# A change to a kernel

A Trainium2 kernel in raw Bass. Each change is traced through the code before it is run; then its result is given, and at the end why.

## The inputs

From the reference program:

~~~python
D_MODEL = 1024
BATCH = 1
SEQ = 256
DEPTH = 2
GRID_W = 64
CTX_LEN = 256
EPS = 1e-6
N_MOD = 6
MLA_HEADS = 4
Q_LORA = 256
KV_LORA = 128
QK_NOPE = 64
QK_ROPE = 32
V_HEAD = 64
MLA_WIDTH = MLA_HEADS * V_HEAD
MLA_SCALE = (QK_NOPE + QK_ROPE) ** -0.5
ROPE_THETA = 10000.0
Q_BLOCK = 128
SC_WIDTH = 256
SC_KERNEL = 3
SSD_HEADS = 8
SSD_HEAD_DIM = 64
SSD_WIDTH = SSD_HEADS * SSD_HEAD_DIM
SSD_GROUPS = 2
SSD_STATE = 64
SSD_CONV = 3
SSD_CHUNK = 128
SSD_GN = SSD_GROUPS * SSD_STATE
SSD_XBC = SSD_WIDTH + 2 * SSD_GN
D_MIX = MLA_WIDTH + SC_WIDTH + SSD_WIDTH
IN_MLA = Q_LORA + KV_LORA + QK_ROPE
IN_SC = 3 * SC_WIDTH
IN_SSD = SSD_WIDTH + SSD_XBC + 2 * SSD_HEADS
D_IN = IN_MLA + IN_SC + IN_SSD
D_FF = 4 * D_MODEL
HEAD_DIM = 64
PLE_DIM = 256
BLOCK = 128
N_MIXERS = 3
LN_EPS = 1e-5
DEEPNORM_ALPHA = (2 * DEPTH) ** 0.25
DEEPNORM_BETA = (8 * DEPTH) ** -0.25
A_GROUPS = ((128, 1), (512, 4), (2048, 16))
A_HEADS = D_MODEL // HEAD_DIM
A_WIDTH = A_HEADS * HEAD_DIM
def setup_inputs(seed=0):
    out = dict(first_inputs(seed))
    for name, value in second_inputs(seed + 1).items():
        if name != "x":
            out[name + "_2"] = value
    return out
def setup_inputs(seed=0):
    import zlib
    import numpy as np
    out = dict(_drawn_inputs(seed))
    spreads = {}
    factors = {'ctx': 4.209,
     'mla_q_norm': 8.0,
     'w_uq': 3.072,
     'mla_kv_norm': 8.0,
     'ssd_conv_b': 8.0,
     'ssd_d': 30.777,
     'b_sinks_2': 8.0,
     'ssd_a_log': 7.032,
     'ssd_dt_bias': 2.987,
     'ssd_norm': 3.229}
    for name, (base, spread) in spreads.items():
        noise = np.random.default_rng([zlib.crc32(name.encode()), seed]).standard_normal(out[name].shape)
        drawn = base * np.exp(spread * noise) if base else spread * noise
        out[name] = jnp.asarray(drawn.astype(out[name].dtype))
    for name, factor in factors.items():
        out[name] = (out[name] * factor).astype(out[name].dtype)
    return out
~~~

## The kernel

This version passes the check below. Parts that the changes do not touch are left out, as marked.

~~~python
import math
import numpy as np
import concourse.bass as bass
from concourse import mybir
F32 = mybir.dt.float32
F32R = mybir.dt.float32r
ALU = mybir.AluOpType
ACT = mybir.ActivationFunctionType
AX = mybir.AxisListType
P = 128
D = 1024
KC = D // P
SEQ = 256
T = 2 * SEQ
# ... lines 15 to 17 left out
LAYERS = 2
# ... lines 19 to 21 left out
MLA_HEADS, NOPE, ROPE, VH = 4, 64, 32, 64
# ... lines 23 to 25 left out
SSD_HEADS, STATE = 8, 64
CHUNKS = T // P
# ... lines 28 to 98 left out
    def tick(self, *keys):
        self.n += 1
        Signal.newest[0] = self
        for k in keys:
            self.mine[k] = self.n
        return self.sem, 1
    def at(self, key):
        return self.counts[key] if self.counts is not None else 1
class Waits:
    def __init__(self, engine):
        self.engine, self.reached = engine, {}
    def wait_ge(self, signal, value):
        if value > self.reached.get(signal.name, 0):
            self.reached[signal.name] = value
            self.engine.wait_ge(signal.sem, value)
class Unit:
    def __init__(self, kind, loads, n, key, id, blocks, x, t=None):
        self.kind, self.loads, self.n, self.key, self.id = kind, loads, n, key, id
# ... lines 117 to 122 left out
        self.alone = False
        self.bank = None
        self.halves = None
def build(nc, A, out, counts):
    signals = {}
    def signal(name):
        signals[name] = Signal(name, nc.alloc_semaphore(name), None if counts is None else counts[name])
        return signals[name]
    def so_far():
        s = Signal.newest[0]
        return (s, s.n) if s is not None else (s_gemm, 0)
# ... lines 134 to 146 left out
    s_cs_tok = signal("cs_tok")
    s_cst = signal("cst")
# ... lines 149 to 155 stand in the diff
    s_dve_chain = signal("dve_chain")
    s_e2 = signal("e2")
    s_ecs = signal("ecs")
    s_ee = signal("ee")
# ... lines 160 to 167 left out
    s_gt = signal("gt")
# ... lines 169 to 200 left out
    s_mla_y = signal("mla_y")
    s_mod_col = signal("mod_col")
    s_mod_row = signal("mod_row")
    s_mod_t = signal("mod_t")
# ... lines 205 to 239 left out
    s_ssd_gt = signal("ssd_gt")
    s_ssd_m = signal("ssd_m")
    s_ssd_row = signal("ssd_row")
    s_ssd_sq = signal("ssd_sq")
    s_ssd_st = signal("ssd_st")
    s_ssd_sum = signal("ssd_sum")
    s_ssd_tk = signal("ssd_tk")
    s_ssd_y = signal("ssd_y")
    s_ssd_yn = signal("ssd_yn")
    s_ssd_ys = signal("ssd_ys")
    s_st = signal("st")
# ... lines 251 to 263 left out
    s_xc = signal("xc")
# ... lines 265 to 268 left out
    s_xtk = signal("xtk")
# ... lines 270 to 277 left out
    def at(name, shape, offset, dt=F32):
        return nc.alloc_sbuf_tensor_at(name, shape, dt, offset=offset).ap()
# ... lines 280 to 286 left out
    def region(start, items):
        made = []
# ... lines 289 to 300 left out
    ident = place("ident_sb", [P, P])
# ... lines 302 to 316 left out
    modT = [place(f"modT{i}", [P, 48, 2]) for i in range(LAYERS)]
# ... lines 318 to 321 left out
    pick = place("pick", [P, 2])
    mrow = [place(f"mod_row{i}", [P, 256]) for i in range(3)]
# ... lines 324 to 328 left out
    eps_c = place("eps_c", [P, 2])
    small = place("small", [P, 192])
# ... lines 331 to 343 left out
    (M0, M1, EC0, EC1, E01, E11, GT), o = region(R3, [(n, [P, T]) for n in ("M0", "M1", "EC0", "EC1", "E01", "E11")] + [("GT", [P, 2, T])])
    (CTd, E00, E10, M2, M3, EC2, EC3), o = region(o, [("CTd", [P, 2, T])] + [(n, [P, T]) for n in ("E00", "E10", "M2", "M3", "EC2", "EC3")])
    assert o <= R4
    EE, MM_, EC = [[E00, E01], [E10, E11]], [M0, M1, M2, M3], [EC0, EC1, EC2, EC3]
    XW = {(0, 0): YM[:, 4], (0, 1): YM[:, 5], (1, 0): YM[:, 6], (1, 1): YM[:, 7], (2, 0): M2, (3, 1): M3}
    (XN0, H320, XN1, H321), o = region(R5, [(n, [P, 2, T]) for n in ("XN0", "H320", "XN1", "H321")])
    (SQ0, SQ1, ACC, RS), _ = region(R5 + 2 * size([P, KC, T]), [(n, [P, T]) for n in ("SQ0", "SQ1", "ACC", "RS")])
    (ZS, XC, dtT), o = region(R5, [("ZS", [P, 4, T]), ("XC", [P, 6, T]), ("dtT", [P, T])])
    TINY = ("XR", "AB", "EX", "DN", "RD", "Z1", "Z2", "PL", "DT", "LA", "CS", "DF", "WW", "AA", "NCS")
    tiny, o = region(o, [(n, [P, 4, 16]) for n in TINY])
    XR, AB, EX, DN, RD, Z1, Z2, PL, DT, LA, CS, DF, WW, AA, NCS = tiny
    (DEC,), U0 = region(o, [("DEC", [P, 4, 8])])
    (QC, CK, KR, GC, GB, CV0, CV1), o = region(U0, [("QC", [P, 2, T]), ("CK", [P, T]), ("KR", [P, T]), ("GC", [P, 2, T]), ("GB", [P, 2, T]), ("CV0", [P, T]), ("CV1", [P, T])])
    (XP0, XP1, TP), o = region(o, [("XP0", [P, 2, 258]), ("XP1", [P, 2, 258]), ("TP", [P, 2, 2, 258])])
    (Sin, ST, XTK), o = region(U0, [("Sin", [P, 4, 512]), ("ST", [P, 4, 512]), ("XTK", [P, 4, 640])])
# ... lines 359 to 379 left out
    banks = [nc.alloc_psum_tensor(f"bank{i}", [P, 512], F32).ap() for i in range(4)]
    wide = nc.alloc_psum_tensor("bank45", [P, 1024], F32).ap()
# ... lines 382 to 388 stand in the diff
    x_in = nc.alloc_semaphore("x_in")
    vec_in = nc.alloc_semaphore("vec_in")
# ... lines 391 to 394 left out
    units, steps = [], []
    def fm(w, rows, col, n, blocks, kind, key, x, t, between=None, more=()):
# ... lines 397 to 441 left out
    def lone_mod(l, m, bank=None):
        u = without_step(mod_units, l, m, m + 1)
        u.alone, u.bank = True, bank
# ... lines 445 to 484 left out
    def one_k(k):
# ... lines 486 to 488 left out
        for kind in kinds:
# ... lines 490 to 523 left out
    def gap_units(first, second):
        u0 = without_step(*first)
        made = [lone_mod(*fill.pop(0), 3 + n) for n in range(3)]
# ... lines 527 to 556 left out
    for l in range(LAYERS):
# ... lines 558 to 562 left out
        if l > 0:
            gap_end(made)
        steps.append(("mla_proj", l))
        att = [(l, h, sg) for h in range(MLA_HEADS) for sg in ((0, 1) if l == 0 else (1,))]
        for i in range(len(att) + 3):
# ... lines 568 to 574 stand in the diff
        for c in range(CHUNKS):
# ... lines 576 to 610 stand in the diff
        for u in made:
            steps.append(("mod_col", u))
        steps.append(("mod_fuse", l, "g1"))
        steps.append(("unit", u_out))
# ... lines 615 to 620 left out
        u0, u1, made = gap_units((ff1_unit, 0, 0), (ff1_unit, 0, 1))
# ... lines 622 to 635 left out
        u0, u1, made = gap_units((kv_unit, 1), (q_unit, 1)) if l == 0 else (None, None, [])
# ... lines 637 to 644 left out
        for kind, n in zip(("att2_first", "att2_second", "att2_turn", "att2_pv"), at_units):
# ... lines 646 to 648 left out
        for kind in kinds:
# ... lines 650 to 667 left out
        for kind in ("att2_pv", "att2_turn", "att2_first", "att2_second"):
# ... lines 669 to 718 left out
    for u in units:
        u.halves_next = 2 * sum(v.id <= u.id + 1 for v in split_units) - 1
        u.halves_ahead = u.halves_next + sum(v.id == u.id + 2 for v in split_units)
        if u.halves is not None:
# ... lines 723 to 728 stand in the diff
    mla_last = {l: (l, MLA_HEADS - 1, 1) for l in range(LAYERS)}
    mod_step = {st[1].key: n for n, st in enumerate(steps) if st[0] in ("unit", "mod_mm") and st[1].kind == "mod"}
# ... lines 731 to 740 left out
    def bc(ap, shape):
        return ap.broadcast_to(shape)
    def pair_of(h):
        return (h - 3) // 2 if h >= 3 and h % 2 == 1 else None
    def t_of(l):
        return ALL if l == 0 else X
    def parts(kind, l, which=None):
# ... lines 748 to 750 left out
    def part(i, kind, l, which, k, t):
        pair, t0 = parts(kind, l, which)
# ... lines 753 to 760 left out
        kind = u.x[0]
        if kind in ("h", "y", "f"):
# ... lines 763 to 842 left out
    def _(engine):
        pe = Waits(engine)
        readers = [()] * 8
        def acquire(b, *read_by):
            for signal, key in readers[b]:
                pe.wait_ge(signal, signal.at(key))
            readers[b] = read_by
            return banks[b]
        gemm_turn = [0]
        def next_bank(tag, *read_by):
            gemm_turn[0] += 1
            bank_of[tag] = gemm_turn[0] % 3
            return acquire(gemm_turn[0] % 3, *read_by)
# ... lines 856 to 871 left out
            return nc.tensor.matmul(o, wl, xh, start=False, stop=stop, skip_group_check=shared)
        pending, open_ = [], {}
# ... lines 874 to 879 stand in the diff
            if at_bank is None:
                b = next_bank(("mod_t", key), (s_mod_t, key))
            else:
                bank_of[("mod_t", key)] = at_bank
                b = acquire(at_bank, (s_mod_t, key))
            for j in range(2):
                ins = nc.tensor.matmul(b[:, 2 * j:2 * j + 2], mrow[mod_no[key] % 3][:, j * P:(j + 1) * P], pick, start=True, stop=True)
            ins.then_inc(*s_mod_col.tick(key))
# ... lines 888 to 893 stand in the diff
                    b = acquire(u.bank, (s_mod_row, u.key))
                pe.wait_ge(s_cs, s_cs.at(0))
# ... lines 896 to 900 left out
                                               start=turn == 0, stop=turn == 1)
                ins.then_inc(*s_gemm.tick(("blk", u.id, 0)))
# ... lines 903 to 909 stand in the diff
                for half in halves:
                    s = (2 * u.sid + half) % HALF_SLOTS
                    pe.wait_ge(s_lo_ready, s_lo_ready.at(2 * u.sid + half))
                    b = next_bank((u.id, half), (s_pj, (u.key[0], 2 * u.key[1] + half)))
# ... lines 914 to 1030 left out
        def mla_att(att, i):
# ... lines 1032 to 1039 left out
            if i < len(att):
# ... lines 1041 to 1045 left out
                for j in range(2):
                    b = acquire(3 + j, (s_mla_e, (att[i], j)))
                    q0 = sg * SEQ + j * P
                    nc.tensor.matmul(b[:, 0:nk], QT[0:QK, h, q0:q0 + P], KT[0:QK, h, 0:nk], start=True, stop=True)\
                        .then_inc(*s_mla_s.tick((att[i], j)))
            if i > 2:
# ... lines 1052 to 1054 left out
                for kt in range(nt):
                    pe.wait_ge(s_mla_pt, s_mla_pt.at((att[i - 3], 1)))
                    ins = nc.tensor.matmul(b[:, 0:SEQ], VV[:, kt, (h // 2) * P:(h // 2) * P + P], PT[(i - 3) % 2][:, kt, :],
                                    start=kt == 0, stop=kt == nt - 1)
                ins.then_inc(*s_mla_o.tick(att[i - 3]))
# ... lines 1060 to 1065 left out
        def ssd_cs(l):
# ... lines 1067 to 1076 left out
                                CS[:, :, 8 * d:8 * d + 8], start=True, stop=True)
            ins.then_inc(*s_ssd_a.tick((l, "last")))
            b = acquire(7, (s_cst_lo, l))
# ... lines 1080 to 1092 stand in the diff
                b = acquire(5 + 2 * g, (s_gt, (l, g)))
                r = slice(64 * g, 64 * g + 64)
                for c in range(CHUNKS):
                    ins = nc.tensor.matmul(b[:, c * P:(c + 1) * P], XC[r, 4, c * P:(c + 1) * P], XC[r, 5, c * P:(c + 1) * P],
                                    start=True, stop=True)
                ins.then_inc(*s_ssd_gt.tick((l, g)))
        def ssd_state(l, c):
# ... lines 1100 to 1106 left out
            ins.then_inc(*s_ssd_st.tick((l, c)))
        def ssd_head(l, h):
            cc = range(CHUNKS) if l == 0 else range(2, 4)
            t0 = cc[0] * P
            n = len(cc) * P
            if h < SSD_HEADS:
                pe.wait_ge(s_sel, s_sel.at(0))
                pe.wait_ge(s_cst_lo, s_cst_lo.at(l))
                b = acquire(6, (s_ecs, (l, h)))
                rows_ = sel_r[0:48].rearrange("p a b -> p (a b)")[:, 256 * h + 64:256 * h + 192]
                nc.tensor.matmul(b[:, 0:n], rows_, CST[0:48, t0:T], start=True, stop=True).then_inc(*s_ssd_row.tick((l, h)))
                for d in (0, 1):
                    b = acquire(3 + d, (s_ee, (l, h, d)))
                    nc.tensor.matmul(b[:, 0:n], sel_r[0:48, 2 * h + d, :], CST[0:48, t0:T], start=True, stop=False)
                    nc.tensor.matmul(b[:, 0:n].rearrange("p (c t) -> p c t", t=P), ident_r, bc(tri_neg_r[:, d:d + 1, :], [P, len(cc), P]),
                                     start=False, stop=True).then_inc(*s_ssd_row.tick((l, h, d)))
            p = pair_of(h)
            if p is not None:
# ... lines 1125 to 1131 stand in the diff
                    for w, of in ((XTK, MM_), (Sin, EC)):
                        for e in (0, 1):
                            f = 64 * (2 * p + e)
                            ins = nc.tensor.matmul(b[64 * e:64 * e + 64, c * P - t0:c * P - t0 + P], w[:, c, f:f + 64], of[(2 * p + e) % 4][:, ts_],
                                                   start=w is XTK, stop=w is Sin)
                ins.then_inc(*s_ssd_y.tick((l, p)))
            if h == 7:
                ssd_total(l, 0, acquire(6, (s_inv, ("ssd", l, 0))))
# ... lines 1140 to 1145 left out
        def ssd_out(l):
# ... lines 1147 to 1269 left out
        for st in steps:
# ... lines 1271 to 1282 left out
                init()
            elif kind == "init_x":
# ... lines 1285 to 1290 stand in the diff
                norm_sum(0, "mix", *args)
            elif kind == "rows":
# ... lines 1293 to 1336 left out
    def _(engine):
# ... lines 1338 to 1353 left out
        late = []
        def run_late():
            while late:
                late.pop(0)()
                act.wait_ge(*so_far())
# ... lines 1359 to 1598 left out
        def mla_proj(l):
# ... lines 1600 to 1608 left out
            for j in range(4):
                act.wait_ge(s_mla_v, s_mla_v.at((l, j)))
                f(VV[:, j, :], banks[(7, 3, 4, 5)[j]][:, 0:256], ACT.Copy).then_inc(*s_vv.tick((l, j)))
# ... lines 1612 to 1615 left out
        def mla_att(att, i):
            if 1 < i < len(att) + 2:
                nt = 4 if att[i - 2][2] else 2
                if i >= 4:
                    act.wait_ge(s_mla_o, s_mla_o.at(att[i - 4]))
                for j in (0, 1):
                    act.wait_ge(s_mla_t, s_mla_t.at((att[i - 2], j)))
                    f(PT[i % 2][:, 0:nt, j * P:(j + 1) * P], banks[5 + j][:, 0:nt * P].rearrange("p (k q) -> p k q", q=P),
                      ACT.Copy).then_inc(*s_mla_pt.tick((att[i - 2], j)))
            if i < len(att):
                nk = T if att[i][2] else SEQ
                for j in (0, 1):
                    act.wait_ge(s_mla_mx, s_mla_mx.at((att[i], j)))
                    c = 8 * (i % 2)
                    f(PR[i % 2][j][:, 0:nk], banks[3 + j][:, 0:nk], ACT.Exp, bias=small[:, c + 2 + j:c + 3 + j], scale=MLA_SCALE,
                      accum_out=small[:, c + 4 + j:c + 5 + j]).then_inc(*s_mla_e.tick((att[i], j)))
# ... lines 1632 to 1635 left out
        def ssd_cs(l):
            act.wait_ge(s_df, s_df.at(l))
            f(WW, DF, ACT.Exp).then_inc(*s_ww.tick(l))
            for d in (0, 1):
                r = slice(64 * d, 64 * d + 64)
                ins = f(DEC[r], banks[6][r, 32 * d:32 * d + 32].rearrange("p (c h) -> p c h", c=4), ACT.Exp)
# ... lines 1642 to 1654 stand in the diff
            lo, hi = slice(0, 64), slice(64, 128)
            to = {0: ((Sin, 1, lo), (ST, 0, hi)), 1: ((ST, 1, lo), (Sin, 0, hi)), 2: ((ST, 2, lo),), 3: ((ST, 3, hi),)}[c]
            for dst, at_, r in to:
                ins = f(dst[r, at_, :], b[r, :], ACT.Copy)
            ins.then_inc(*s_st.tick((l, c)))
        def ssd_head(l, h):
            cc = range(CHUNKS) if l == 0 else range(2, 4)
            t0 = cc[0] * P
            if h < SSD_HEADS:
                act.wait_ge(s_mla_y, s_mla_y.at(mla_last[l]))
                if h >= 4:
                    act.wait_ge(s_ssd_y, s_ssd_y.at((l, (h - 4) // 2)))
                act.wait_ge(s_ssd_row, s_ssd_row.at((l, h)))
                f(EC[h % 4][:, t0:T], banks[6][:, 0:T - t0], ACT.Exp).then_inc(*s_ecs.tick((l, h)))
                act.wait_ge(s_ncs, s_ncs.at(l))
                if h >= 2:
                    act.wait_ge(s_ssd_m, s_ssd_m.at((l, h - 2)))
                for d in (0, 1):
                    act.wait_ge(s_ssd_row, s_ssd_row.at((l, h, d)))
                    for c in cc:
                        ins = f(EE[d][h % 2][:, c * P:(c + 1) * P], banks[3 + d][:, c * P - t0:c * P - t0 + P], ACT.Exp,
                                bias=NCS[:, c, 8 * d + h:8 * d + h + 1])
                    ins.then_inc(*s_ee.tick((l, h, d)))
            if h == 6:
                square_ys(l, 0)
# ... lines 1680 to 1690 stand in the diff
                y_hi(l, 5)
        def square_ys(l, j):
            t0 = t_of(l)[0]
            act.wait_ge(s_gz, s_gz.at((l, j)))
            f(SQS[:, j, t0:T], YM[:, 4 + j, t0:T], ACT.Square, scale=2 * 256 ** -0.5).then_inc(*s_ssd_sq.tick((l, j)))
        def y_hi(l, k):
            t = t_of(l)
            sl = slice(t[0], t[1])
            f(hi_part("y", l, None, k, sl), YM[:, k, sl], ACT.Copy).then_inc(*s_yh.tick((l, k)))
# ... lines 1700 to 1707 stand in the diff
                act.wait_ge(s_ssd_yn, s_ssd_yn.at((l, k - 4)))
                y_hi(l, k)
        def att2_exp(ip, part):
# ... lines 1711 to 1714 left out
            for e in (0, 1):
                neg, total = att_col(ip, 1, e, part), att_col(ip, 2, e, part)
                p_ = att_p(ip, e)
                f(p_[:, a:a + n], p_[:, a:a + n], ACT.Exp, bias=small[:, neg:neg + 1], scale=SCALE,
                  accum_out=small[:, total:total + 1]).then_inc(*s_e2.tick((ip, part, e)))
            if i == 1 and part == 1:
                sink = att_col(ip, 4)
                act.wait_ge(s_sk2, s_sk2.at(ip))
                f(small[:, sink:sink + 4], small[:, sink:sink + 4], ACT.Exp).then_inc(*s_e2.tick((ip, "sink")))
        def att2_turn(ip):
# ... lines 1725 to 1729 left out
            if i == 0:
                for n in (0, 1):
                    for e in (0, 1):
                        act.wait_ge(s_t2, s_t2.at((ip, n, e)))
                        f(APT[:, e, 512 * n:512 * n + 512], banks[3 + 3 * e + n], ACT.Copy).then_inc(*s_pt2.tick((ip, n, e)))
                act.wait_ge(s_t2, s_t2.at((ip, 2, 0)))
                f(APT[:, :, 1024:1152], banks[5][:, 0:SEQ].rearrange("p (e q) -> p e q", e=2), ACT.Copy).then_inc(*s_pt2.tick((ip, 2, 0)))
# ... lines 1737 to 1745 left out
        for st in steps:
# ... lines 1747 to 1770 left out
            elif kind == "consts":
# ... lines 1772 to 1775 left out
                f(sel_r[0:48], sel[0:48], ACT.Copy).then_inc(*s_sel.tick(0))
# ... lines 1777 to 1792 left out
            elif kind == "ssd_tok":
                ssd_tok(*args)
            elif kind == "ssd_state":
                ssd_state(*args)
            elif kind == "ssd_head":
# ... lines 1798 to 1803 stand in the diff
                for k in range(KC):
                    act.wait_ge(s_x_new, s_x_new.at((1, "ffn", k)))
                    f(HA[:, k, :], XT[:, k, SEQ:T], ACT.Copy).then_inc(*s_x2_hi.tick((0, k)))
# ... lines 1807 to 1814 left out
            elif kind == "p_split":
                i = args[0]
                act.wait_ge(s_p_t, s_p_t.at(i))
                f(PH, banks[6].rearrange("p (k t) -> p k t", k=2), ACT.Copy).then_inc(*s_p_hi.tick(i))
            elif kind == "ln_sum":
                i = args[0]
                act.wait_ge(s_ln_total, s_ln_total.at((i, "mean")))
                f(SH[0][:, 0, :], banks[7][:, 0:SEQ], ACT.Copy, scale=1.0 / D).then_inc(*s_ln_stat.tick((i, "mean")))
# ... lines 1823 to 1825 left out
            elif kind == "ln":
# ... lines 1827 to 1829 left out
                for k in range(KC):
                    act.wait_ge(s_ln_v, s_ln_v.at((i, k)))
                    f(parts2("g2", i)[0][:, k, :], V32[:, k, :], ACT.Identity, bias=vec2(f"ln_b{i}", k)).then_inc(*s_g2_hi.tick((i, k)))
                for k in range(KC):
                    f(XT[:, k, SEQ:T], V32[:, k, :], ACT.Identity, bias=vec2(f"ln_b{i}", k)).then_inc(*s_ln_x.tick((i, k)))
# ... lines 1835 to 1841 left out
    def _(engine):
# ... lines 1843 to 1855 left out
        late = []
        def run_late():
            while late:
                late.pop(0)()
                dve.wait_ge(*so_far())
        def chain(ins):
            ins.then_inc(*s_dve_chain.tick(s_dve_chain.n))
            dve.wait_ge(*so_far())
# ... lines 1864 to 1905 left out
        def unit(u):
            splits(u.halves_next)
            dve.wait_ge(*so_far())
# ... lines 1909 to 1911 left out
            dve.wait_ge(*so_far())
            kind = u.kind
# ... lines 1914 to 1920 stand in the diff
                    b = bank(u, 1)
                    dve.wait_ge(s_u_out, s_u_out.at((l, "gc", 1)))
# ... lines 1923 to 1934 left out
                elif part in ("bc", "xs0", "xs1"):
                    for bi in (0, 1):
# ... lines 1937 to 1939 left out
                        if n >= 2:
                            dve.wait_ge(s_xc, s_xc.at(("n", n - 2)))
# ... lines 1942 to 1998 left out
            elif kind == "out2":
# ... lines 2000 to 2002 left out
                for bi in (0, 1):
                    m = 2 * j + bi
                    def add(i=i, m=m):
# ... lines 2006 to 2016 left out
            elif kind == "gate":
# ... lines 2018 to 2024 left out
                v.tensor_tensor(XT[:, m, SEQ:T], XT[:, m, SEQ:T], RR[j % 2], ALU.add).then_inc(*s_x2_new.tick((i, 2 * j), (i, 2 * j + 1)))
                if i == 0:
                    def part():
                        dve.wait_ge(s_x2_hi, s_x2_hi.at((1, 2 * j + 1)))
                        dve.wait_ge(s_x2_new, s_x2_new.at((0, 2 * j + 1)))
                        hi, lo = parts2("x2", 1)
                        rest(lo[:, m, :], XT[:, m, SEQ:T], hi[:, m, :], s_parts2.tick((1, 2 * j), (1, 2 * j + 1)))
                    late.append(part)
        def conv(l, name, j, blocks, src, dst, signal, key, s0=0):
# ... lines 2034 to 2042 left out
        flushed = set()
        def mod_flush(key):
            if key in flushed:
                return
# ... lines 2047 to 2053 stand in the diff
            a, n, last_key = {"mix": (0, 16, (l, 7)), "g1": (16, 8, (l, 11)), "ffn": (24, 16, (l, 19)), "g2": (40, 8, (l, 23))}[part]
            dve.wait_ge(s_mod_t, s_mod_t.at(last_key))
            m = modT[l][:, a:a + n, :]
            chain(v.tensor_tensor(m, m, bc(vec(l, "b_mod", a, n).unsqueeze(2), [P, n, 2]), ALU.add))
            if part in ("mix", "ffn"):
                g = vec(l, "g_pre_mix" if part == "mix" else "g_pre_ffn", 0, KC)
                v.scalar_tensor_tensor(out=fA, in0=modT[l][:, a + KC:a + 2 * KC, :], scalar=1.0, in1=bc(g.unsqueeze(2), [P, KC, 2]),
                                       op0=ALU.add, op1=ALU.mult).then_inc(*s_fused.tick((l, part), *((l, part, j) for j in range(4))))
            else:
                g = vec(l, "g_post_mix" if part == "g1" else "g_post_ffn", 0, KC)
                v.tensor_tensor(fG, m, bc(g.unsqueeze(2), [P, KC, 2]), ALU.mult).then_inc(*s_fused.tick((l, part)))
        def fuse_pair(j):
            dve.wait_ge(s_vt, s_vt.at(0))
            for key in ((0, j), (0, 4 + j)):
                dve.wait_ge(s_mod_t, s_mod_t.at(key))
# ... lines 2069 to 2074 left out
        def refine(key, src, h, tmp, eps):
# ... lines 2076 to 2078 left out
            v.scalar_tensor_tensor(out=h, in0=tmp, scalar=3.0, in1=h, op0=ALU.add, op1=ALU.mult).then_inc(*s_inv.tick(key))
# ... lines 2080 to 2220 left out
        def ssd_cs(l):
# ... lines 2222 to 2234 left out
            v.tensor_tensor(WW, WW, DT, ALU.mult).then_inc(*s_wd.tick(l))
            dve.wait_ge(s_cst, s_cst.at(l))
            v.tensor_tensor(CST[32:48, :], banks[7][0:16, :], CST[0:16, :].bitcast(F32), ALU.subtract).then_inc(*s_cst_lo.tick(l))
        def ssd_g(l):
# ... lines 2239 to 2286 stand in the diff
                v.scalar_tensor_tensor(out=YM[:, 4 + p, t0:T], in0=XC[:, p, t0:T], scalar=d_skip[:, l, p:p + 1],
                                       in1=banks[5 if p % 2 else 7][:, 0:T - t0], op0=ALU.mult, op1=ALU.add).then_inc(*s_ssd_ys.tick((l, p)))
# ... lines 2289 to 2298 stand in the diff
                v.scalar_tensor_tensor(out=y, in0=y, scalar=vec(l, "ssd_norm", j), in1=RSS[:, g, t0:T], op0=ALU.mult, op1=ALU.mult)\
                    .then_inc(*s_ssd_yn.tick((l, j)))
        def y_lo(l, k):
            t = t_of(l)
            sl = slice(t[0], t[1])
            dve.wait_ge(s_yh, s_yh.at((l, k)))
            rest(lo_part("y", l, None, k, sl), YM[:, k, sl], hi_part("y", l, None, k, sl), s_parts_y.tick((l, k)))
        def y_low(l, u):
            dve.wait_ge(s_ce, s_ce.at((l, 7)))
            for half in (0, 1):
                y_lo(l, 2 * half)
# ... lines 2310 to 2319 stand in the diff
            G = 3 if i == 0 else 1
            a, n = (0, G * P) if part == 0 else (G * P, G * SEQ)
# ... lines 2322 to 2327 left out
            for e in (0, 1):
# ... lines 2329 to 2333 left out
                v.tensor_tensor_reduce(out=att_p(ip, e)[:, a:a + n], in0=src[:, 0:n], in1=mask[:, a:a + n], scale=1.0, scalar=-3e38,
                                       op0=ALU.add, op1=ALU.max, accum_out=small[:, c:c + 1]).then_inc(*s_mx2.tick((ip, part, e)))
# ... lines 2336 to 2341 left out
            elif part == 1:
                for e in (0, 1):
                    cc = slice(c + 2 * e, c + 2 * e + 2)
# ... lines 2345 to 2354 left out
        def att2_scale(ip):
# ... lines 2356 to 2359 left out
            if i == 1:
                chain(v.tensor_tensor(small[:, total:total + 4], small[:, total:total + 4], small[:, sink:sink + 4], ALU.add))
                v.reciprocal(small[:, inv:inv + 4], small[:, total:total + 4]).then_inc(*s_p_inv.tick(ip))
# ... lines 2363 to 2370 left out
        def att2_y(ip):
# ... lines 2372 to 2380 left out
            def low():
                hi, lo = parts2("y2", i)
# ... lines 2383 to 2386 left out
        for at_step, st in enumerate(steps):
            kind, args = st[0], st[1:]
            dve.wait_ge(*so_far())
            if kind == "unit":
                unit(args[0])
            elif kind == "silu_c":
# ... lines 2393 to 2401 stand in the diff
            elif kind == "mod_col":
                mod_flush(args[0].key)
# ... lines 2404 to 2468 left out
            elif kind == "ln":
# ... lines 2470 to 2472 left out
                hi, lo = parts2("g2", i)
# ... lines 2474 to 2484 left out
    def _(engine):
# ... lines 2486 to 2490 left out
        nc.gpsimd.memset(small, 0.0).then_inc(*s_ones.tick(1))
# ... lines 2492 to 2499 left out
        for st in steps:
            kind, args = st[0], st[1:]
            pool.wait_ge(*so_far())
# ... lines 2503 to 2511 left out
            elif kind == "att2_second" and args[0][0] == 1:
                ip = args[0]
                pool.wait_ge(s_p_inv, s_p_inv.at(ip))
                for e in (0, 1):
                    for part, (a, n) in enumerate(((0, P), (P, SEQ))):
                        c = att_col(ip, 3, e, part)
# ... lines 2518 to 2536 stand in the diff
                pool.wait_ge(s_mla_y, s_mla_y.at(mla_last[l]))
                nc.gpsimd.memset(Sin[0:64, 0, :], 0.0)
                nc.gpsimd.memset(Sin[64:128, 1, :], 0.0).then_inc(*s_sin0.tick(l))
            elif kind == "ssd_head":
                l, h = args
                t0 = t_of(l)[0]
                if h < SSD_HEADS:
                    pool.wait_ge(s_ctd, s_ctd.at(l))
                    pool.wait_ge(s_ecs, s_ecs.at((l, h)))
                    nc.gpsimd.tensor_tensor(EC[h % 4][:, t0:T], CTd[:, h // 4, t0:T], EC[h % 4][:, t0:T], ALU.mult).then_inc(*s_ce.tick((l, h)))
                if 0 < h <= SSD_HEADS:
                    g = h - 1
                    pool.wait_ge(*so_far())
                    m = MM_[g % 4]
                    pool.wait_ge(s_gt, s_gt.at((l, 1)))
                    pool.wait_ge(s_ssd_m, s_ssd_m.at((l, g)))
                    nc.gpsimd.tensor_tensor(m[:, t0:T], m[:, t0:T], GT[:, g // 4, t0:T], ALU.mult).then_inc(*s_mg.tick((l, g)))
# ... lines 2554 to 2581 left out
~~~

## The check

Each version is built for the chip and then run in the instruction-level simulator with its race detector on. The run must end, and the outputs must be finite and agree with the reference within bounds. A version can fail by a data race, a semaphore race, a deadlock, NaN or inf, wrong values, a read of memory that it has not written, or a refusal by the build. The simulator fills memory that was never written with NaN and refuses most reads of bytes that still belong to an earlier tile. The race detector takes semaphore waits and drains, with what follows from them, as order. Queue order serves between TensorE's matmuls and transposes, except in the row-tile case below; on another engine it does not order a compute instruction's write after an earlier compute instruction's read, whatever the distance. It also counts as data races, when nothing orders them, two engines on one PSUM bank and 32-partition quadrant, reads included; two matmuls from different row tiles of one tiling mode into one bank and quadrant; and two Pool instructions in which different Q7 cores both read or both write the same 16 partitions, the cores being counted from each operand's start partition. A wait on an engine's compute instruction covers its earlier compute instructions. Most reads of SBUF or PSUM bytes last written under another tensor's name are refused, padding included.

## Change 1, to the kernel above

~~~diff
--- before.py
+++ after.py
@@ -149,7 +149,6 @@
     s_ncs = signal("ncs")
     s_mg = signal("mg")
     s_sin0 = signal("sin0")
-    s_rec_back = signal("rec_back")
     s_ctd = signal("ctd")
     s_dec = signal("dec")
     s_df = signal("df")
@@ -382,7 +381,7 @@
     banks += [wide[:, 0:512], wide[:, 512:1024]]
     wide_odd = nc.alloc_psum_tensor("bank67", [P, 1024], F32).ap()
     banks += [wide_odd[:, 0:512], wide_odd[:, 512:1024]]
-    bank_of = {}
+    bank_of, column_of = {}, {}
     raw_in = [nc.alloc_semaphore(f"raw_in{i}") for i in range(RAW_SLOTS)]
     consts_in = nc.alloc_semaphore("consts_in")
     rope_in = nc.alloc_semaphore("rope_in")
@@ -568,7 +567,8 @@
             steps.append(("mla_att", att, i))
             if i < MLA_FILLED:
                 filler(*FILL["mla"][l])
-        steps.append(("ssd_tok", l))
+            for n in {len(att) - 1: (0, 1), len(att): (2,), len(att) + 1: (3, 4)}.get(i, ()):
+                steps.append(("ssd_tok", l, n))
         steps.append(("ssd_head", l, 0))
         steps.append(("ssd_g", l))
         filler(*FILL["g"][l])
@@ -576,35 +576,39 @@
             steps.append(("ssd_state", l, c))
         filler(*FILL["head"][l])
         for h in range(1, SSD_HEADS):
-            if h == 2:
+            steps.append(("ssd_head", l, h))
+            if h == 1:
                 steps.append(("ssd_rec", l))
-            steps.append(("ssd_head", l, h))
             filler(*FILL["head"][l])
-        steps.append(("mod_flush",))
         def out_unit(i):
             fm(A["w_out"][l], 0, 256 * i, 256, two, "wout", (l, i), ("y", l), [t1] * 2)
         u_out = without_step(out_unit, 0)
         u_out.by_k, u_out.halves, u_out.first_half_done = True, (3, 4), None
         u_out.sid = next_sid() - 1
         made = [lone_mod(*fill.pop(0), (3, 7)[n]) for n in range(2 if l == 0 else 0)]
+        steps.append(("y_low", l, u_out))
         steps.append(("ssd_head", l, 8))
         steps.append(("split_hi", 2 * u_out.sid + 1))
+        steps.append(("ssd_head", l, 9))
+        steps.append(("one_k", u_out, 0))
+        steps.append(("one_k", u_out, 1))
         for u in made[:1]:
             steps.append(("mod_mm", u))
+        steps.append(("ssd_out", l))
+        steps.append(("scan_flush",))
+        for u in made[:1]:
             steps.append(("mod_row", u))
-        steps.append(("ssd_head", l, 9))
-        steps.append(("y_low", l, u_out))
-        steps.append(("ssd_out", l))
+        for k in (2, 3, 4):
+            steps.append(("one_k", u_out, k))
         for u in made[:1]:
             steps.append(("mod_pick", u))
-        for k in range(4):
-            steps.append(("one_k", u_out, k))
+        steps.append(("one_k", u_out, 5))
         for u in made[1:]:
             steps.append(("mod_mm", u))
         steps.append(("y_split", l))
         for u in made[1:]:
             steps.append(("mod_row", u))
-        for k in range(4, KC):
+        for k in (6, 7):
             steps.append(("one_k", u_out, k))
         for u in made[1:]:
             steps.append(("mod_pick", u))
@@ -723,6 +727,7 @@
             u.halves_next, u.halves_ahead = (2 * u.sid + n for n in u.halves)
     N_HALF = 2 * len(split_units)
     mods = [u.key for u in units if u.kind == "mod"]
+    lone = {u.key for u in units if u.alone}
     mod_no = {key: n for n, key in enumerate(mods)}
     last_win = {u.key[0]: u.id for u in units if u.kind == "win"}
     h_by_dve = {True: (2, 4, 6), False: (0, 1, 3, 5)}
@@ -874,6 +879,15 @@
         def mod_flush(left):
             while len(pending) > left:
                 mod_pick(pending.pop(0), None)
+        def scan_flush():
+            b = acquire(6, *((s_mod_t, key) for key in pending))
+            for n, key in enumerate(pending):
+                pe.wait_ge(s_mod_row, s_mod_row.at(key))
+                bank_of[("mod_t", key)], column_of[key] = 6, 4 * n
+                for j in range(2):
+                    ins = nc.tensor.matmul(b[:, 4 * n + 2 * j:4 * n + 2 * j + 2], mrow[mod_no[key] % 3][:, j * P:(j + 1) * P], pick, start=True, stop=True)
+                ins.then_inc(*s_mod_col.tick(key))
+            pending.clear()
         def mod_pick(key, at_bank):
             pe.wait_ge(s_mod_row, s_mod_row.at(key))
             pe.wait_ge(s_pick, s_pick.at(0))
@@ -888,6 +902,7 @@
         def unit(u, halves=(0, 1), only=None):
             if u.kind == "mod":
                 if u.bank is None:
+                    mod_flush(1)
                     b = next_bank((u.id, 0), (s_mod_row, u.key))
                 else:
                     bank_of[(u.id, 0)] = u.bank
@@ -903,7 +918,6 @@
                 if u.alone:
                     return
                 pending.append(u.key)
-                mod_flush(2)
                 return
             if u.kind == "proj":
                 (xh, xl), t_at = x_parts(u)
@@ -1080,13 +1094,13 @@
             for c in range(CHUNKS):
                 ins = nc.tensor.transpose(b[0:16, c * P:(c + 1) * P], CS[:, c, :], ident)
             ins.then_inc(*s_ssd_a.tick((l, "cst")))
-        def ssd_tok(l):
-            for n, j in enumerate((4, 0, 1, 2, 3)):
-                pe.wait_ge(s_xc, s_xc.at((l, j)))
-                b = acquire(5 + 2 * (n % 2), (s_xtk, (l, j)))
-                for c in range(CHUNKS):
-                    ins = nc.tensor.transpose(b[:, c * P:(c + 1) * P], XC[:, j, c * P:(c + 1) * P], ident)
-                ins.then_inc(*s_ssd_tk.tick((l, j)))
+        def ssd_tok(l, n):
+            j = (4, 0, 1, 2, 3)[n]
+            pe.wait_ge(s_xc, s_xc.at((l, j)))
+            b = next_bank(("tok", l, j), (s_xtk, (l, j)))
+            for c in range(CHUNKS):
+                ins = nc.tensor.transpose(b[:, c * P:(c + 1) * P], XC[:, j, c * P:(c + 1) * P], ident)
+            ins.then_inc(*s_ssd_tk.tick((l, j)))
         def ssd_g(l):
             pe.wait_ge(s_xc, s_xc.at((l, 5)))
             for g in (0, 1):
@@ -1125,7 +1139,6 @@
                 pe.wait_ge(s_mg, s_mg.at((l, 2 * p + 1)))
                 pe.wait_ge(s_ce, s_ce.at((l, 2 * p + 1)))
                 pe.wait_ge(s_rec, s_rec.at(l))
-                pe.wait_ge(s_rec_back, s_rec_back.at(l))
                 b = acquire(5 if p % 2 else 7, (s_ssd_ys, (l, p)))
                 for c in cc:
                     ts_ = slice(c * P, (c + 1) * P)
@@ -1285,6 +1298,8 @@
                 init_x()
             elif kind == "mod_flush":
                 mod_flush(0)
+            elif kind == "scan_flush":
+                scan_flush()
             elif kind == "norm_sum":
                 norm_sum(*args[:2])
             elif kind == "sum_part":
@@ -1642,13 +1657,13 @@
             ins.then_inc(*s_dec.tick(l))
             act.wait_ge(s_ssd_a, s_ssd_a.at((l, "cst")))
             f(CST[0:16, :], banks[7][0:16, :], ACT.Copy).then_inc(*s_cst.tick(l))
-        def ssd_tok(l):
+        def ssd_tok(l, n):
+            run_late()
+            j = (4, 0, 1, 2, 3)[n]
             act.wait_ge(s_sc, s_sc.at((l, 1)))
-            act.wait_ge(s_mla_y, s_mla_y.at(mla_last[l]))
-            for n, j in enumerate((4, 0, 1, 2, 3)):
-                act.wait_ge(s_ssd_tk, s_ssd_tk.at((l, j)))
-                f(XTK[:, :, j * P:(j + 1) * P], banks[5 + 2 * (n % 2)].rearrange("p (c f) -> p c f", c=4), ACT.Copy)\
-                    .then_inc(*s_xtk.tick((l, j)))
+            act.wait_ge(s_ssd_tk, s_ssd_tk.at((l, j)))
+            f(XTK[:, :, j * P:(j + 1) * P], banks[bank_of[("tok", l, j)]].rearrange("p (c f) -> p c f", c=4), ACT.Copy)\
+                .then_inc(*s_xtk.tick((l, j)))
         def ssd_state(l, c):
             act.wait_ge(s_ssd_st, s_ssd_st.at((l, c)))
             b = banks[(5, 7)[c % 2]]
@@ -1680,11 +1695,10 @@
                 square_ys(l, 1)
             elif h == 8:
                 half_root(s_ssd_sum, ("ssd", l, 0), banks[6][:, 0:T - t0], RSS[:, 0, t0:T], 0)
-                act.wait_ge(s_ssd_y, s_ssd_y.at((l, 2)))
-                for k in range(4):
-                    y_hi(l, k)
+                run_late()
                 square_ys(l, 2)
             elif h == 9:
+                square_ys(l, 3)
                 act.wait_ge(s_ssd_m, s_ssd_m.at((l, 7)))
                 act.wait_ge(s_ssd_yn, s_ssd_yn.at((l, 1)))
                 y_hi(l, 4)
@@ -1700,8 +1714,12 @@
         def ssd_out(l):
             t = t_of(l)
             sl = slice(t[0], t[1])
-            square_ys(l, 3)
             half_root(s_ssd_sum, ("ssd", l, 1), banks[4][:, 0:t[1] - t[0]], RSS[:, 1, sl], 0)
+        def y_low(l, u):
+            f(small[0:1, 60:61], small[0:1, 61:62], ACT.Abs_reciprocal_sqrt, bias=eps_c[0:1, 0:1])
+            act.wait_ge(s_ssd_y, s_ssd_y.at((l, 2)))
+            for k in range(4):
+                y_hi(l, k)
         def y_split(l):
             act.wait_ge(s_mg, s_mg.at((l, 7)))
             for k in (6, 7):
@@ -1798,6 +1816,8 @@
                 ssd_head(*args)
             elif kind == "ssd_out":
                 ssd_out(*args)
+            elif kind == "y_low":
+                y_low(*args)
             elif kind == "y_split":
                 y_split(*args)
             elif kind == "split2":
@@ -1914,7 +1934,7 @@
             if kind == "mod":
                 n = mod_no[u.key]
                 if n >= 2:
-                    late.append(lambda: mod_flush(mods[n - 2]))
+                    mod_flush(mods[n - 2])
             elif kind == "win":
                 l, part = u.key
                 if part == "val" and u.packed:
@@ -2047,7 +2067,8 @@
             flushed.add(key)
             l, i = key
             dve.wait_ge(s_mod_col, s_mod_col.at(key))
-            v.tensor_copy(modT[l][:, 2 * i:2 * i + 2, :], banks[bank_of[("mod_t", key)]][:, 0:4].rearrange("p (b c) -> p b c", b=2))\
+            o = column_of[key] if key in column_of else 0
+            v.tensor_copy(modT[l][:, 2 * i:2 * i + 2, :], banks[bank_of[("mod_t", key)]][:, o:o + 4].rearrange("p (b c) -> p b c", b=2))\
                 .then_inc(*s_mod_t.tick(key))
         def mod_fuse(l, part):
             dve.wait_ge(s_vt, s_vt.at(l))
@@ -2239,48 +2260,58 @@
             dve.wait_ge(s_mla_y, s_mla_y.at(mla_last[l]))
             dve.wait_ge(s_wd, s_wd.at(l))
             dve.wait_ge(s_xtk, s_xtk.at((l, 3)))
-            for c, d in XW:
+            def weigh(c, d):
                 v.tensor_tensor(XW[c, d].rearrange("p (h f) -> p h f", h=8), XTK[:, c, 0:512].rearrange("p (h f) -> p h f", h=8),
                                 bc(WW[:, c, 8 * d:8 * d + 8].unsqueeze(2), [P, 8, 64]), ALU.mult).then_inc(*s_xw.tick((l, c, d)))
+            for c, d in XW:
+                if c < 2:
+                    weigh(c, d)
+            for g in (0, 1):
+                dve.wait_ge(s_ssd_gt, s_ssd_gt.at((l, g)))
+                v.tensor_copy(GT[:, g, :], banks[5 + 2 * g]).then_inc(*s_gt.tick((l, g)))
+            for c, d in XW:
+                if c >= 2:
+                    weigh(c, d)
             dve.wait_ge(s_xc, s_xc.at((l, 5)))
             for g in (0, 1):
                 for d in (0, 1):
                     ins = v.tensor_copy(CTd[64 * d:64 * d + 64, g, :], XC[64 * g:64 * g + 64, 5, :])
             ins.then_inc(*s_ctd.tick(l))
-            for g in (0, 1):
-                dve.wait_ge(s_ssd_gt, s_ssd_gt.at((l, g)))
-                v.tensor_copy(GT[:, g, :], banks[5 + 2 * g]).then_inc(*s_gt.tick((l, g)))
         def ssd_rec(l):
             dve.wait_ge(s_dec, s_dec.at(l))
             dve.wait_ge(s_sin0, s_sin0.at(l))
-            r = slice(0, 64)
-            for a, b in ((1, 2), (2, 3)):
-                dve.wait_ge(s_st, s_st.at((l, a)))
+            lo, hi = slice(0, 64), slice(64, 128)
+            for n, (r, a, b) in enumerate(((lo, 1, 2), (hi, 0, 3), (lo, 2, 3), (hi, 3, 2))):
+                dve.wait_ge(s_st, s_st.at((l, max(a, 1))))
                 chain(v.tensor_tensor(Sin[r, b, :].rearrange("p (h d) -> p h d", h=8), Sin[r, a, :].rearrange("p (h d) -> p h d", h=8),
                                       bc(DEC[r, a, :].unsqueeze(2), [64, 8, 64]), ALU.mult))
                 ins = v.tensor_tensor(Sin[r, b, :], Sin[r, b, :], ST[r, a, :], ALU.add)
-                if b == 2:
+                if n < 3:
                     chain(ins)
                 else:
                     ins.then_inc(*s_rec.tick(l))
-        def ssd_head(l, h):
+        def ssd_m(l, g):
             cc = range(CHUNKS) if l == 0 else range(2, 4)
             t0 = cc[0] * P
-            if 0 < h <= SSD_HEADS:
-                g = h - 1
-                if g >= 4:
-                    dve.wait_ge(s_ssd_y, s_ssd_y.at((l, (g - 4) // 2)))
-                elif g >= 2:
-                    dve.wait_ge(s_ssd_st, s_ssd_st.at((l, 3)))
-                m = MM_[g % 4]
-                dve.wait_ge(s_ee, s_ee.at((l, g, 0)))
-                chain(v.tensor_tensor(m[:, t0:T].rearrange("p (c t) -> p c t", t=P), EE[0][g % 2][:, t0:T].rearrange("p (c t) -> p c t", t=P),
-                                      bc(DT[:, cc[0]:CHUNKS, g:g + 1], [P, len(cc), P]), ALU.mult))
-                dve.wait_ge(s_ee, s_ee.at((l, g, 1)))
-                for c in cc:
-                    ins = v.scalar_tensor_tensor(out=m[:, c * P:(c + 1) * P], in0=EE[1][g % 2][:, c * P:(c + 1) * P],
-                                                 scalar=DT[:, c, 8 + g:9 + g], in1=m[:, c * P:(c + 1) * P], op0=ALU.mult, op1=ALU.add)
-                ins.then_inc(*s_ssd_m.tick((l, g)))
+            if g >= 4:
+                dve.wait_ge(s_ssd_y, s_ssd_y.at((l, (g - 4) // 2)))
+            elif g >= 2:
+                dve.wait_ge(s_ssd_st, s_ssd_st.at((l, 3)))
+            m = MM_[g % 4]
+            dve.wait_ge(s_ee, s_ee.at((l, g, 0)))
+            chain(v.tensor_tensor(m[:, t0:T].rearrange("p (c t) -> p c t", t=P), EE[0][g % 2][:, t0:T].rearrange("p (c t) -> p c t", t=P),
+                                  bc(DT[:, cc[0]:CHUNKS, g:g + 1], [P, len(cc), P]), ALU.mult))
+            dve.wait_ge(s_ee, s_ee.at((l, g, 1)))
+            for c in cc:
+                ins = v.scalar_tensor_tensor(out=m[:, c * P:(c + 1) * P], in0=EE[1][g % 2][:, c * P:(c + 1) * P],
+                                             scalar=DT[:, c, 8 + g:9 + g], in1=m[:, c * P:(c + 1) * P], op0=ALU.mult, op1=ALU.add)
+            ins.then_inc(*s_ssd_m.tick((l, g)))
+        def ssd_head(l, h):
+            t0 = t_of(l)[0]
+            if 0 < h < SSD_HEADS:
+                ssd_m(l, h - 1)
+            if h == SSD_HEADS - 1:
+                ssd_m(l, h)
             p = pair_of(h)
             if p is not None:
                 dve.wait_ge(s_ssd_y, s_ssd_y.at((l, p)))
@@ -2289,10 +2320,14 @@
                 dve.wait_ge(s_ssd_ys, s_ssd_ys.at((l, p)))
                 v.tensor_tensor(YM[:, 4 + p, t0:T], YM[:, 4 + p, t0:T], ZS[:, p, t0:T], ALU.mult).then_inc(*s_gz.tick((l, p)))
             if h == 8:
-                ssd_norm(l, 0, banks[6])
-        def ssd_norm(l, g, b):
+                ssd_root(l, 0, banks[6])
+            elif h == 9:
+                ssd_scale(l, 0)
+        def ssd_root(l, g, b):
             t0 = t_of(l)[0]
             refine(("ssd", l, g), b[:, 0:T - t0], RSS[:, g, t0:T], SQS[:, 2 * g, t0:T], EPS)
+        def ssd_scale(l, g):
+            t0 = t_of(l)[0]
             dve.wait_ge(s_inv, s_inv.at(("ssd", l, g)))
             for j in (2 * g, 2 * g + 1):
                 y = YM[:, 4 + j, t0:T]
@@ -2310,10 +2345,13 @@
                 y_lo(l, 2 * half + 1)
                 splits(2 * u.sid + half)
         def ssd_out(l):
-            ssd_norm(l, 1, banks[4])
+            y_lo(l, 4)
+            y_lo(l, 5)
+            ssd_root(l, 1, banks[4])
+            ssd_scale(l, 1)
         def y_split(l):
             dve.wait_ge(s_ssd_yn, s_ssd_yn.at((l, 3)))
-            for k in range(4, KC):
+            for k in (6, 7):
                 y_lo(l, k)
         def att2_max(ip, part):
             i, p = ip
@@ -2393,9 +2431,9 @@
                 v.memset(cs, 0.0).then_inc(*s_cs_zero.tick(0))
                 engine.wait_ge(vec_in, 16 * (1 + len(VEC2)))
                 v.tensor_reduce(pick, ident.rearrange("p (q j) -> p j q", q=4)[:, 0:2, :], AX.X, ALU.add).then_inc(*s_pick.tick(0))
-            elif kind == "mod_flush":
+            elif kind in ("mod_flush", "scan_flush"):
                 for key in mods:
-                    if at_step > mod_step[key] and key not in flushed:
+                    if at_step > mod_step[key] and key not in flushed and key not in lone:
                         mod_flush(key)
             elif kind == "mod_fuse":
                 mod_fuse(*args)
@@ -2518,19 +2556,6 @@
                         p_ = att_p(ip, e)[:, a:a + n]
                         ins = nc.gpsimd.tensor_tensor(p_, p_, bc(small[:, c:c + 1], [P, n]), ALU.mult)
                 ins.then_inc(*s_p2_pool.tick(ip))
-            elif kind == "ssd_rec":
-                l = args[0]
-                pool.wait_ge(s_dec, s_dec.at(l))
-                pool.wait_ge(s_st, s_st.at((l, 1)))
-                r = slice(64, 128)
-                for a, b in ((0, 3), (3, 2)):
-                    pool.wait_ge(*so_far())
-                    nc.gpsimd.tensor_tensor(Sin[r, b, :].rearrange("p (h d) -> p h d", h=8), Sin[r, a, :].rearrange("p (h d) -> p h d", h=8),
-                                            bc(DEC[r, a, :].unsqueeze(2), [64, 8, 64]), ALU.mult).then_inc(*s_rec_back.tick((l, "decayed", a)))
-                    pool.wait_ge(s_rec_back, s_rec_back.at((l, "decayed", a)))
-                    pool.wait_ge(s_st, s_st.at((l, a)))
-                    nc.gpsimd.tensor_tensor(Sin[r, b, :], Sin[r, b, :], ST[r, a, :], ALU.add)\
-                        .then_inc(*s_rec_back.tick((l, "added", a), *([l] if a == 3 else [])))
             elif kind == "ssd_g":
                 l = args[0]
                 pool.wait_ge(s_sc, s_sc.at((l, 1)))
~~~

### Trace

1. Hunks in order.
- `s_rec_back` removed; `column_of` added.
- `ssd_tok` split into five steps placed between the last `mla_att` steps.
- `ssd_rec` placed after head 1; the `mod_flush` step before the out unit dropped; `y_low` moved before head 8; `one_k` 0, 1 moved ahead of `ssd_out`; `scan_flush` added after `ssd_out`.
- `lone` set added. PE `scan_flush` uses bank 6, columns `4 * n`. The PE flush for mod units becomes `mod_flush(1)` before the GEMM.
- `ssd_tok` uses `next_bank` (banks 0 to 2); ACT loses its `s_mla_y` wait there and gains `run_late()`.
- PE drops the `s_rec_back` wait.
- ACT: `square_ys(l, 3)` in head 9, `y_hi` 0 to 3 in a new `y_low`, with a dummy activation on `small[0:1, 60:61]`.
- DVE: `mod_flush` immediate, column offset `o`, `GT` copies between the `XW` products, all four recurrence links in `ssd_rec`, `ssd_m(l, 7)` at head 7, root and scale separated, `y_lo` 4, 5 in `ssd_out`.
- Pool: `ssd_rec` removed.

2. Removed signal. `s_rec_back` had its waits in the PE pair code and in Pool; both are deleted, along with the ticks. No printed wait is left over.

3. `ssd_tok`. PE waits `s_xc.at((l, j))`, takes a bank with reader `(s_xtk, (l, j))`, and ticks `s_ssd_tk`. ACT reads `banks[bank_of[("tok", l, j)]]`. PE is built before ACT, so the name exists. Could PE want a bank whose reader is a mod row still in ACT's `late`? `run_late()` comes before ACT waits on `s_ssd_tk`, so no circle forms.
What does `XTK` cover? From U0: QC 4096, CK 2048, KR 2048, GC 4096, GB 4096 end at 16384. `Sin` and `ST` take 8192 each, so `XTK` is 16384 to 26624, over CV0, CV1, XP0, XP1 and half of TP. These are convolution buffers. ACT still has `act.wait_ge(s_sc, s_sc.at((l, 1)))`. Whether another convolution uses them after that tick stands in left-out lines.

4. `ssd_rec`. Trips are (lo,1,2), (hi,0,3), (lo,2,3), (hi,3,2); waits are `s_st` of 1, 1, 2, 3. `Sin[hi,0]` and `ST[lo,1]` come from state 1, `ST[hi,0]` from state 0, earlier on ACT and covered. `Sin[hi,3]` is complete after trip 2, before trip 4 reads it. `chain` puts a semaphore wait between dependent DVE operations, which the Trainium skill's Vector page demands because program order does not make a same-engine read-after-write safe. Both SBUF inputs start at partition 0 or both at 64, so the quadrant warning does not apply. The last add ticks `s_rec`, on which PE still waits. The values equal the old recurrence.

5. `ssd_m(l, 7)` at head 7. It waits `s_ssd_y.at((l, 1))`, ticked at PE head 5, and `s_ee.at((l, 7, d))`, from ACT head 7, which needs `s_ssd_m(l, 5)`. M3 was last read by pair 1. No circle. Pool at h = 8 still takes g = 7.

6. `GT` order. DVE writes XW (0,0) to (1,1), then waits `s_ssd_gt`; PE issues those matmuls in `ssd_g` before any `ssd_state`. Banks 5 and 7 are released by `s_gt`. This is consistent.

7. `y_low` on DVE before head 8. It waits `s_yh` 0 to 3, which ACT gives in its own `y_low`. `splits(2 * u.sid + 1)` may need ACT's `split_hi`, after ACT head 8. That head needs `s_ssd_sum(l, 0)` from PE head 7 and `s_gz(l, 2)`, from DVE head 7 before `y_low`. Nothing later on DVE is required by the printed lines. The target offsets of the y parts are left out.

8. Dummy activation. It reads `small` column 61, which `memset(small, 0.0)` fills, and `eps_c[0:1, 0:1]` as bias. The operand shapes match.

9. Mod pipeline. Before unit n, pending is [n-2, n-1]; `mod_flush(1)` picks n-2, then n is appended, leaving [n-1, n]. DVE in unit n flushes `mods[n - 2]`. At `scan_flush` DVE therefore lacks n-1 and n, the same two keys that PE has pending. The row of n is produced by ACT's `run_late()` in head 8. Lone keys are excluded by `key not in lone`.

10. `scan_flush` on PE with pending [n-1, n]. `acquire(6, ...)` first waits the old reader `s_inv("ssd", l, 0)`; `refine` and `half_root` are then done with bank 6. The loop by hand:
- trip 0: wait `s_mod_row(n-1)`, two matmuls into bank 6 columns 0:2 and 2:4, then `ins.then_inc(*s_mod_col.tick(key))`, value v.
- trip 1: wait `s_mod_row(n)`, two matmuls into bank 6 columns 4:6 and 6:8, tick v+1.
`start=True` clears only written bits, not data, so the first four columns keep their values.

11. What does DVE do between v and v+1? Its loop runs `for key in mods`, so key n-1 first: `dve.wait_ge(s_mod_col, s_mod_col.at(key))` with value v, then `v.tensor_copy(modT..., banks[6][:, 0:4])`. That read of bank 6, all 128 partitions, may start once trip 0 is complete. PE trip 1 writes the same bank, all four quadrants. PE has no wait on `s_mod_t(n-1)` inside the loop; the readers registered by `acquire` act only on the next acquire. DVE does not wait for v+1 before the first copy. `s_mod_row(n)` is an ACT tick and orders nothing against this DVE copy. The pair is unordered. The columns differ, but the Trainium skill's PSUM page says that disjoint columns of one bank and quadrant still collide, and that a TensorE write against a VectorE read is such a collision. The check counts it as a data race.

12. Are two keys really pending? In layer 0 regular mod units come from `filler` after the g, state and head steps, and the only flush just ahead of the out unit was removed. Any two regular mod units since the last flush leave two keys. The `FILL` counts are left out, but the columns `4 * n` exist only for more than one key. With a single key the conflict would vanish.

13. The other places: `square_ys(l, 3)` keeps its `s_gz` wait; `ssd_scale(l, 0)` waits `s_inv`; `y_hi(l, 4)` waits `s_ssd_yn(l, 1)`, which DVE gives in head 9; `y_lo` 4 and 5 follow DVE's wait on `s_ssd_y(l, 3)`. None closes a circle.

14. Weighing. The firm fault is in `scan_flush`: the completion tick of the first key releases a DVE read of bank 6 while PE still writes the second key's columns there. Values would stay right and nothing hangs, so the race detector is expected to report it first. The lesser doubts are the unseen overlaps under `XTK` and the y parts, which would also be races. The forecast is a data race by PSUM bank conflict.

Verdict before the run: it fails with a data race (chance of passing: 13 in 100).

### Result

The version failed with a data race.

~~~text
PsumBankConflict: PSUM bank conflict (core 0): DVE READ(bank67) and the earlier PE WRITE(bank67) both use PSUM bank 6, partitions 0-31, and nothing orders them: the earlier instruction is PE instruction #1050 and engine DVE is only synchronized with PE instructions through #1048.
Prior Instruction I-2011 :  PE Matmult out=[dt.float32@bank67_set+6:[[1024, 128], [1, 2]]] in=[dt.float32@pick_85_set:[[2, 128], [1, 2]], dt.float32@mod_row2_88_set+128:[[256, 128], [1, 128]]] start_tensor_calc=True stop_tensor_calc=True tile_size=(128, 128) tile_position=(0, 0)  update:S[mod_col]++1
Current Instruction I-15124 : DVE TensorCopy wait:S[mod_col]>=23 out=[dt.float32@modT0_79_set+88:[[96, 128], [1, 4]]] in=[dt.float32@bank67_set:[[1024, 128], [1, 4]]]  update:S[mod_t]++1
~~~

## Trying a fix

Steps 10 and 11 found it: mod_col>=23 releases DVE's copy of bank 6 columns 0:4 after PE #1048, while PE #1050 writes columns 6:8 from mod_row2. A repair can give both pending keys one tick, placed on the last matmul.

~~~diff
--- before.py
+++ after.py
@@ -887,5 +887,6 @@
                 for j in range(2):
                     ins = nc.tensor.matmul(b[:, 4 * n + 2 * j:4 * n + 2 * j + 2], mrow[mod_no[key] % 3][:, j * P:(j + 1) * P], pick, start=True, stop=True)
-                ins.then_inc(*s_mod_col.tick(key))
+            if pending:
+                ins.then_inc(*s_mod_col.tick(*pending))
             pending.clear()
         def mod_pick(key, at_bank):
~~~

Signal.tick takes several keys and gives them one count, so each DVE copy waits for every matmul of the group, and the next acquire(6) waits for both s_mod_t keys. The guard covers a flush with nothing pending. DVE needed the second row in this step anyway, so no new circle appears. A fault in the later steps or in layer 1, likely around left-out row code or the y parts, could still surface. Chance of passing: 82 in 100.

The patched version passed the check.

The pass confirms that the shared tick orders both DVE copies after the last bank 6 matmul, and that the check finds no second fault in the later steps, in layer 1 or in the y parts, whose left-out lines the forecast guessed at. The patch cures the fault: DVE's first copy now also waits for the second key's matmuls, and bank 6 still serves all pending keys. The pass settles nothing about a chip.

## Why change 1 failed

The check's text and the Trainium skill's PSUM page decide it: two engines on one bank and quadrant conflict, even at disjoint columns. Before the change, `mod_pick` took a bank per key through `next_bank`, whose reader `s_mod_t` guarded reuse. On a chip (not run), the page says overlapping accesses raise `PSUM_COLLISION` and colliding reads mostly return wrong data, so harm is possible whenever the two coincide.

The trace in hindsight. The trace's forecast was right, and step 11 decided it. The message bears out its v and v+1: the wait is for 23, and #1048 fits the last matmul of trip 0. Step 12 inferred two pending keys while the `FILL` counts are left out; a write at +6 beside a read of columns 0:4 settles that. The claim in step 9 that ACT's `run_late()` in head 8 yields the last row rests on left-out lines, as do the overlaps under `XTK` in step 3 and the y parts in step 7. The patched version keeps those places and passed, so the check found no fault there; that says nothing about a chip.

To carry over. When a change packs several results for another engine into one PSUM bank, check that the reader's wait covers the last write to that bank and quadrant, not just the write of its own columns, or that the writer waits for the reader before its next write there.
